# A change to a kernel

A Trainium2 kernel in Tile. Each change is traced through the code before it is run; then its result is given, and at the end why.

## The inputs

From the reference program:

~~~python
D_MODEL = 2048
BATCH = 1
SEQ = 256
DEPTH = 2
GRID_W = 64
CTX_LEN = 256
N_MIXERS = 2
MIXER_S5 = 0
MIXER_POOL = 1
S5_GROUP = 16
S5_GROUPS = D_MODEL // S5_GROUP
S5_STATE = 64
S5_DT_MIN = 0.001
S5_DT_MAX = 0.1
POOL_WINDOWS = (2, 4, 8, 16)
POOL_GROUPS = len(POOL_WINDOWS)
POOL_CH = D_MODEL // POOL_GROUPS
D_FF = ((8 * D_MODEL // 3 + 255) // 256) * 256
N_MOD = 6
RMS_EPS = 1e-6
POS_BASE = 10000.0
N_S5_LAYERS = (DEPTH + 1) // 2
N_POOL_LAYERS = DEPTH // 2
kernel_name = "hybrid_s5_pool_convffn_dit"
_drawn_inputs = setup_inputs
def setup_inputs(seed: int = 0) -> dict:
    key = jax.random.key(seed)
    ks = jax.random.split(key, 24)
    f32 = jnp.float32
    nrm = lambda k, shp: jax.random.normal(k, shp, f32)
    G, P, C = S5_GROUPS, S5_STATE, S5_GROUP
    s5_lam_re = -0.5 + 0.01 * nrm(ks[5], (N_S5_LAYERS, 2, G, P))
    s5_lam_im = math.pi * jnp.arange(P, dtype=f32) + 0.01 * nrm(ks[6], (N_S5_LAYERS, 2, G, P))
    s5_log_step = jax.random.uniform(ks[7], (N_S5_LAYERS, 2, G), f32,
                                     math.log(S5_DT_MIN), math.log(S5_DT_MAX))
    ffn_conv = 0.3 * nrm(ks[18], (DEPTH, 3, 2 * D_FF))
    ffn_conv = ffn_conv.at[:, 1].add(1.0)
    return {
        "x": nrm(ks[0], (BATCH, SEQ, D_MODEL)),
        "c": nrm(ks[1], (BATCH, D_MODEL)),
        "ctx": nrm(ks[2], (BATCH, CTX_LEN, D_MODEL)),
        "c_ctx": nrm(ks[3], (D_MODEL,)),
        "ada_w": 0.5 * D_MODEL ** -0.5 * nrm(ks[4], (DEPTH, D_MODEL, N_MOD * D_MODEL)),
        "ada_b": 0.01 * nrm(ks[8], (DEPTH, N_MOD * D_MODEL)),
        "norm_g": 1.0 + 0.05 * nrm(ks[9], (DEPTH, 4, D_MODEL)),
        "s5_lam_re": s5_lam_re,
        "s5_lam_im": s5_lam_im,
        "s5_log_step": s5_log_step,
        "s5_b_re": (2 * C) ** -0.5 * nrm(ks[10], (N_S5_LAYERS, 2, G, P, C)),
        "s5_b_im": (2 * C) ** -0.5 * nrm(ks[11], (N_S5_LAYERS, 2, G, P, C)),
        "s5_c_re": P ** -0.5 * nrm(ks[12], (N_S5_LAYERS, 2, G, C, P)),
        "s5_c_im": P ** -0.5 * nrm(ks[13], (N_S5_LAYERS, 2, G, C, P)),
        "s5_d": nrm(ks[14], (N_S5_LAYERS, D_MODEL)),
        "s5_glu_w": D_MODEL ** -0.5 * nrm(ks[15], (N_S5_LAYERS, D_MODEL, 2 * D_MODEL)),
        "pool_w": POOL_CH ** -0.5 * nrm(ks[16], (N_POOL_LAYERS, POOL_GROUPS, POOL_CH, POOL_CH)),
        "pool_scale": 1.0 + 0.1 * nrm(ks[17], (N_POOL_LAYERS, D_MODEL)),
        "ffn_up": D_MODEL ** -0.5 * nrm(ks[19], (DEPTH, D_MODEL, 2 * D_FF)),
        "ffn_conv": ffn_conv,
        "ffn_conv_b": 0.01 * nrm(ks[20], (DEPTH, 2 * D_FF)),
        "ffn_down": D_FF ** -0.5 * nrm(ks[21], (DEPTH, D_FF, D_MODEL)),
    }
def setup_inputs(seed=0):
    import zlib
    import numpy as np
    out = dict(_drawn_inputs(seed))
    spreads = {}
    factors = {'ctx': 33.248,
     'c_ctx': 36.995,
     'ada_b': 3.257,
     's5_lam_re': 64.0,
     'ffn_conv_b': 8.0,
     's5_lam_im': 3.144,
     's5_log_step': 4.293,
     's5_b_re': 4.318,
     's5_b_im': 4.399,
     's5_c_re': 4.35,
     's5_c_im': 4.344}
    for name, (base, spread) in spreads.items():
        noise = np.random.default_rng([zlib.crc32(name.encode()), seed]).standard_normal(out[name].shape)
        drawn = base * np.exp(spread * noise) if base else spread * noise
        out[name] = __import__('jax').numpy.asarray(drawn.astype(out[name].dtype))
    for name, factor in factors.items():
        out[name] = (out[name] * factor).astype(out[name].dtype)
    return out
~~~

## The kernel

This version passes the check below. Parts that the changes do not touch are left out, as marked.

~~~python
import concourse.bass as bass
from concourse import mybir
F16 = mybir.dt.float16
F32 = mybir.dt.float32
I32 = mybir.dt.int32
AF = mybir.ActivationFunctionType
OP = mybir.AluOpType
PSUM = bass.MemoryType.PSUM
DRAM = bass.MemoryType.DRAM
P = 128
NT = 16
SEQ = 256
NG = 128
HG = 64
NFF = 44
WS = 128.0
EPS = 1e-6
MAGIC = 12582912.0
C_ID, C_BO, C_ON, C_MK, C_SEL, C_E = 0, 128, 256, 384, 400, 408
C_N = C_E + 1024
Q_AB, Q_NG, Q_CB, Q_PS, Q_D, Q_C = 0, 192, 320, 496, 512, 528
Q_N = Q_C + 32
class Net:
    def __init__(self, tc, A):
        self.tc, self.nc, self.A = tc, tc.nc, A
    def tt(self, out, a, b, op):
        self.nc.vector.tensor_tensor(out=out, in0=a, in1=b, op=op)
    def mul(self, out, a, b):
        self.tt(out, a, b, OP.mult)
    def add(self, out, a, b):
        self.tt(out, a, b, OP.add)
    def sub(self, out, a, b):
        self.tt(out, a, b, OP.subtract)
    def ts(self, out, a, s1, op0, s2=None, op1=None):
        if op1 is None:
            self.nc.vector.tensor_scalar(out, a, s1, None, op0)
        else:
            self.nc.vector.tensor_scalar(out, a, s1, s2, op0, op1)
    def stt(self, out, a, s, b, op0, op1):
        self.nc.vector.scalar_tensor_tensor(out, a, s, b, op0, op1)
    def act(self, out, a, f, scale=1.0, bias=0.0):
        if isinstance(bias, float) and bias == 0.0:
            self.nc.scalar.activation(out, a, f, scale=scale)
        else:
            self.nc.scalar.activation(out, a, f, bias=bias, scale=scale)
    def copy(self, out, a, scale=1.0):
        self.act(out, a, AF.Copy, scale)
    def mm(self, out, l, r, start, stop):
        self.nc.tensor.matmul(out, l, r, start=start, stop=stop)
    def rsqrt(self, y, a, t):
        yi = y.bitcast(I32)
        ti = t.bitcast(I32)
        self.ts(ti, a.bitcast(I32), 1, OP.logical_shift_right)
        self.ts(yi, ti, -1.0, OP.mult, 1597463007.0, OP.add)
        for _ in range(3):
            self.stt(t, y, -0.5, y, OP.mult, OP.mult)
            self.mul(t, t, a)
            self.stt(y, t, 1.5, y, OP.add, OP.mult)
# ... lines 59 to 156 left out
    PART = (
# ... lines 158 to 162 left out
    def units(self):
        for i, (m, c0, n) in enumerate(self.PART[:9]):
            kn = 2048 // n
            for k in range(0, NT, kn):
                yield i, k, kn
    def feed(self, n=1):
        for _ in range(n):
            if self.todo:
                self.feed1()
    def feed1(self):
# ... lines 173 to 175 left out
        nq = n // 4
# ... lines 177 to 182 left out
        if k0 == 0:
            self.gv = self.ps_gv.tile([P, nq], F32, tag="gv", name=f"gv{part}")
# ... lines 185 to 195 left out
    def finish(self):
# ... lines 197 to 201 left out
        nq = n // 4
        nb = nq // 128
        rows = self.small.tile([P, nq], F32, tag="rows", name=f"rows{i}")
# ... lines 205 to 210 left out
        pv = self.small.tile([P, 2, 4, nb], F32, tag="pcs", name=f"pcs{i}")
        self.copy(pv, pc.rearrange("p b (r q) -> p r q b", r=2))
        self.nc.gpsimd.tensor_tensor(
            out=self.mod[:, m, :, j0 : j0 + nj].rearrange("p r (q b) -> p r q b", q=4),
            in0=pv,
            in1=ab[:, None].to_broadcast([P, 2, 4, nb]),
            op=OP.add,
        )
    def run(self, dbg=None):
        tc, nc, A = self.tc, self.nc, self.A
        self.unit = 0
        self.full = None
        self.slots = [0, 1, 2]
        self.todo = list(self.units())
        with tc.tile_pool(name="const", bufs=1) as cp, tc.manual_schedule():
            self.con = cp.tile([P, C_E], F32, name="con")
            self.par = cp.tile([P, Q_N], F32, name="par")
            self.cpad = cp.tile([P, NT, 32], F32, name="cpad")
            self.mod = cp.tile([P, 12, 2, NT], F32, name="mod")
            self.Z = cp.tile([P, 4096], F32, name="Z")
            self.st = [cp.tile([P, 2048], F32, name=f"st{i}") for i in range(4)]
            self.G = cp.tile([P, 12288], F32, name="G")
            self.X = cp.tile([P, 4096], F32, name="X")
            self.Y = cp.tile([P, 4160], F32, name="Y")
            self.WH = cp.tile([P, 4096], F32, name="WH")
            self.WL = cp.tile([P, 4096], F32, name="WL")
            zv = lambda h, j: self.Z[:, h * 2048 + j * 1024 : h * 2048 + (j + 1) * 1024].bitcast(F16).rearrange("p (k t) -> p k t", t=SEQ)
            self.zh = [zv(h, 0) for h in range(2)]
            self.zl = [zv(h, 1) for h in range(2)]
            self.one = cp.tile([P, 1], F32, name="one")
            nc.vector.memset(self.one, 1.0)
            nc.sync.dma_start(self.con, A["con"][:, :C_E])
            nc.sync.dma_start(self.par, A["par"])
            cc = self.par[:, Q_C : Q_C + 32].rearrange("p (k r) -> p k r", r=2)
            sg = cp.tile([P, NT, 2], F32, name="sg")
            self.act(sg, cc, AF.Sigmoid)
            nc.vector.memset(self.cpad, 0.0)
            self.mul(self.cpad[:, :, 0:2], sg, cc)
            self.ident = self.con[:, C_ID : C_ID + 128]
            self.ones = self.con[:, C_ON : C_ON + 128]
            self.s5(dbg)
            if dbg == "s5":
                for h in range(2):
                    nc.sync.dma_start(A["dz"][0][:, 8 * h : 8 * h + 8], self.zh[h])
                    nc.sync.dma_start(A["dz"][1][:, 8 * h : 8 * h + 8], self.zl[h])
                return
            self.main()
    def s5(self, dbg):
        tc, nc, A = self.tc, self.nc, self.A
        con, par = self.con, self.par
        with tc.tile_pool(name="s5c", bufs=1) as cp, tc.tile_pool(name="tb", bufs=2) as tb, tc.tile_pool(
            name="small", bufs=1
        ) as self.small, tc.tile_pool(name="ps_gv", bufs=1, space=PSUM) as self.ps_gv, tc.tile_pool(
            name="s5y", bufs=1, space=PSUM
        ) as pp, tc.tile_pool(name="s5tr", bufs=2, space=PSUM) as ptr, tc.tile_pool(name="dr", bufs=1, space=DRAM) as dr:
            self.ps_gc = lambda nm, nb: pp.tile([P, nb, 8], F32, tag="gc", name=nm)
# ... lines 267 to 269 left out
            Z = [self.Z[:, i * 2048 : (i + 1) * 2048] for i in range(2)]
            U = self.Y.rearrange("p (g k) -> p g k", k=64)
            Bb = self.WH[:, 0:3072].rearrange("p (v x) -> p v x", v=3)
            TA = self.WH[:, 3072:4032].rearrange("p (k v g) -> p k v g", k=5, v=3)
            scr = dr.tile([16, P, 240], F32, name="scr")
            QX = cp.tile([P, 3, 8, HG], F32, name="QX")
            QY = self.st[3][:, 0:1536].rearrange("p (v s g) -> p v s g", v=3, s=8)
            QO = cp.tile([P, 3, 8, HG], F32, name="QO")
            ab = cp.tile([P, 2, NG], F32, name="ab")
            fr = cp.tile([P, 3, NG], F32, name="fr")
            rst = cp.tile([P, 2, 32], F32, name="rst")
            ck = cp.tile([P, 4, HG], F32, name="ck")
            gsc = cp.tile([P, 4, 4], F32, name="gsc")
# ... lines 283 to 296 left out
            def pos_lo(x):
                v = x.rearrange("p g (r j) -> p (g r) j", j=8)
                self.add(v, v, pos[:, 0:256][:, :, None].to_broadcast([P, 256, 8]))
            def pos_hi(x, tab):
                v = x.rearrange("p g (r j) -> p g r j", j=8)
                self.add(v, v, tab.rearrange("p (g x) -> p g x", g=64)[:, :, None, :].to_broadcast([P, 64, 4, 8]))
            def stats(x, v):
                st = ptr.tile([P, 16, 32], F32, tag="tr", name=f"st{v}")
                for h in range(2):
                    sq = e[4 + h].rearrange("p (g k) -> p g k", k=32)
                    self.act(sq, x[:, h * 64 : (h + 1) * 64], AF.Square)
                    for k in range(4):
                        self.mm(st, con[:, C_BO : C_BO + 128], sq[:, k * 16 : (k + 1) * 16], h == 0 and k == 0, h == 1 and k == 3)
                return st
            def stats2(sts):
                a = self.small.tile([P, 2, 32], F32, name="ra")
                t = self.small.tile([P, 2, 32], F32, name="rt")
                for v in range(2):
                    nc.vector.tensor_reduce(a[:, v], sts[v].rearrange("p g k -> p k g"), mybir.AxisListType.X, OP.add)
                self.ts(a, a, EPS, OP.add)
                self.rsqrt(rst, a, t)
            def rbc(v):
                return rst[:, v][:, None, :].to_broadcast([P, 64, 32])
            def do(*gens):
                gens = list(gens)
                while gens:
                    for g in list(gens):
                        if next(g, 0) == 0:
                            gens.remove(g)
            def all_(*gens):
                for g in gens:
                    yield from g
                    yield 1
# ... lines 330 to 344 left out
            st_x = stats(xr, 1)
            self.mul(ab, ab, mg[:, None, :].to_broadcast([P, 2, NG]))
            nr, t1, t2 = w[:, 0], w[:, 1], w[:, 3]
            self.ts(nr, ab[:, 0], -1.0, OP.add)
# ... lines 349 to 362 left out
            def bbar(h, g0, g1):
                b = Bb[:, :, g0 * 16 : g1 * 16]
                v = lambda r: b[:, r].rearrange("p (g c) -> p g c", c=16)
                f = lambda r: fr[:, r, h * HG + g0 : h * HG + g1][:, :, None].to_broadcast([P, g1 - g0, 16])
                self.sub(b[:, 0], b[:, 1], b[:, 2])
                yield 1
# ... lines 369 to 379 left out
            def powers(h, pw):
                t = tb.tile([P, 2, 4, HG], F32, tag="t", name=f"pt{h}")
                self.ts(pw[:, 0:2, 0], ab[:, :, h * HG : (h + 1) * HG], 0.0, OP.add)
                n = 1
                while n < 8:
                    a = [pw[:, r, 0:n] for r in range(2)]
                    m = [pw[:, r, n - 1 : n].to_broadcast([P, n, HG]) for r in range(2)]
                    o = [pw[:, r, n : 2 * n] for r in range(2)]
                    self.mul(t[:, 0, :n], a[1], m[1])
# ... lines 389 to 398 left out
            def q_b(QB, pw):
                for lo, s in ((0, 7), (64, 0)):
                    nc.gpsimd.memset(QB[lo : lo + 64, 0, s], 0.0)
                    nc.gpsimd.memset(QB[lo : lo + 64, 1:3, s], 1.0)
                self.copy(QB[0:64, :, 0:7], pw[0:64, 1:4, 6::-1])
                self.copy(QB[64:128, :, 1:8], pw[64:128, 1:4, 0:7])
            def q_o(pw):
                self.copy(QO[0:64], pw[0:64, 1:4])
                self.copy(QO[64:128], pw[64:128, 1:4, ::-1])
            def q_a(pw):
                self.ts(TA[:, 0, 0:2], pw[:, 0:2, 7], 0.0, OP.add)
                t = self.small.tile([P, 2, HG], F32, name="qat", tag="sc1")
                for k in range(5):
                    if k < 4:
                        re, im = TA[:, k, 0], TA[:, k, 1]
                        self.mul(t[:, 0], re, re)
                        self.mul(t[:, 1], im, im)
                        self.stt(TA[:, k + 1, 1], re, 2.0, im, OP.mult, OP.mult)
                        self.sub(TA[:, k + 1, 0], t[:, 0], t[:, 1])
                    self.ts(TA[:, k, 2], TA[:, k, 1], -1.0, OP.mult)
            def gsc4(q, r, l):
                return q[:, r, :, l : l + 8].rearrange("p s g -> p g s")[:, :, :, None].to_broadcast([P, 8, 8, 16])
            def c_load(h, b):
                t = self.small.tile([P, 2, 8, 16], F32, name=f"cb{h}_{b}", tag="cb", bufs=3)
                nc.gpsimd.dma_start(t, A["c"][h * 8 + b])
                self.cb[h, b] = t
            self.cb = {}
            self.bp = {}
            def b_ops(h, b, QB, Bk, Bt):
# ... lines 428 to 430 left out
                Cz = self.small.tile([P, 4, 2, 2, 32], F32, name=f"Cz{h}_{b}", tag="Cz", bufs=2)
                nc.gpsimd.dma_start(Cz, A["cz"][h * 8 + b])
                v = [
                    Bb[:, r, l * 16 : l * 16 + 128].rearrange("p (g c) -> p g c", c=16)[:, :, None, :].to_broadcast([P, 8, 8, 16])
                    for r in range(3)
                ]
# ... lines 437 to 443 left out
            def b_turn(h, b):
                bk, bt, Cz = self.bp.pop((h, b))
                for r in range(2):
                    ps = ptr.tile([P, 8, 128], F32, tag="tr", name=f"pb{h}_{b}_{r}")
                    for g in range(8):
                        nc.tensor.transpose(ps[:, g], bk[:, r, g].rearrange("p s c -> p (s c)"), self.ident)
                    self.copy(bt[:, :, r], ps)
                lg = ptr.tile([P, 2, 512], F32, tag="tr", name=f"lg{h}_{b}")
                for e2 in range(2):
                    for r in range(2):
                        for a in range(4):
                            for dd in range(2):
                                lo = 64 * dd
                                self.mm(
                                    lg[32 * a : 32 * a + 32, dd, 0:128],
                                    Cz[lo : lo + 64, a, e2, r],
# ... lines 460 to 463 left out
                L = self.small.tile([P, 15, 16], F32, name=f"L{h}_{b}", tag="L", bufs=2)
                self.copy(L[:, 7:15].rearrange("p s c -> p (s c)"), lg[:, 1, 0:128])
                self.copy(L[:, 0:7].rearrange("p s c -> p (s c)"), lg[:, 0, 0:112])
                dm = self.small.tile([P, 2, 16], F32, name=f"dm{h}_{b}", tag="dm", bufs=2)
                i = h * 8 + b
                self.copy(dm[:, 0], lg[:, 0, 112:128])
                nc.gpsimd.tensor_scalar(dm[:, 1], con[:, C_MK : C_MK + 16], par[:, Q_D + i : Q_D + i + 1], None, OP.mult)
                for k in range(2):
                    nc.gpsimd.tensor_tensor(out=L[:, 7], in0=L[:, 7], in1=dm[:, k], op=OP.add)
                nc.gpsimd.dma_start(scr[i], L.rearrange("p s c -> p (s c)"))
            def s_unit(h, b, Bt):
                bt = Bt.rearrange("p (g r x) -> p g r x", g=8, r=2)
                for g in range(0, 8, 4):
                    G = b * 8 + g
                    ps = ptr.tile([P, 4, 2, 128], F32, tag="tr", name=f"pS{h}_{b}_{g}")
                    for i in range(4):
                        for r in range(2):
                            self.mm(ps[:, i, r], bt[:, g + i, r], U[:, G + i : G + i + 2].rearrange("p g k -> p (g k)"), True, True)
                    for lo in (0, 64):
                        for k0, n, T, o0 in ((0, 32, Sc, 0), (32, 31, Sl, 1)):
                            c0 = k0 if lo == 0 else k0 + 32 - n
                            src = ps[lo : lo + 64, :, :, c0 : c0 + n]
                            if lo:
                                src = src[:, :, :, ::-1]
                            self.copy(T[lo : lo + 64, o0 : o0 + n, :, G : G + 4].rearrange("p k r g -> p g r k"), src)
            def tree(ga, gb):
                n, st = 16, 2
                ng = gb - ga
                for lev in range(5):
# ... lines 493 to 495 left out
                    A_ = TA[:, lev, 0, ga:gb][:, None, None, :].to_broadcast([P, n, 2, ng])
                    B_ = TA[:, lev, 1:3, ga:gb][:, None].to_broadcast([P, n, 2, ng])
                    t = [tb.tile([P, n, 2, ng], F32, tag="t", name=f"tr{self.nst}_{i}") for i in range(2)]
# ... lines 499 to 507 left out
            def scan(fill, hook):
                A_ = TA[:, 0, 0][:, None, :].to_broadcast([P, 2, HG])
                for k in range(31):
                    H = Sl[:, k]
                    t1 = self.small.tile([P, 2, HG], F32, name=f"sc1_{self.nst}", tag="sc1")
                    t2 = self.small.tile([P, 2, HG], F32, name=f"sc2_{self.nst}", tag="sc2")
# ... lines 514 to 520 left out
            def o_view(b):
                k = b % 3
                return self.G[:, k * 3072 : (k + 1) * 3072].rearrange("p (v g s c) -> p v g s c", v=3, g=8, s=8)
            Mt = [m.rearrange("p (g x) -> p g x", g=16) for m in (self.X[:, 0:2048], self.st[2])]
            Mm = [m.rearrange("p (g x) -> p g x", g=8) for m in (self.X[:, 2048:3072], self.X[:, 3072:4096], e[4][:, 1024:2048])]
            Hm = [QX.rearrange("p v s g -> p (v s g)")[:, i * 768 : (i + 1) * 768].rearrange("p (g v k) -> p g v k", g=8, v=3) for i in range(2)]
            def c_ops(h, b):
                cb = self.cb.pop((h, b))
                cd = self.small.tile([P, 8, 16], F32, name=f"cd{h}_{b}", tag="cd", bufs=2)
                O = o_view(b)
                l = b * 8
                def k(r):
                    c = cd if r == 0 else cb[:, r - 1]
                    self.mul(O[:, r], c[:, :, None, :].to_broadcast([P, 8, 8, 16]), gsc4(QO, r, l))
                self.sub(cd, cb[:, 0], cb[:, 1])
                k(1)
# ... lines 537 to 542 left out
            def m_load(h, b):
                d = scr[h * 8 + b : h * 8 + b + 2].rearrange("u (g c) x -> c (u g) x", c=16)
                for s in range(8):
                    nc.scalar.dma_start(Mt[b // 2 % 2][16 * s : 16 * s + 16], d[:, :, (7 - s) * 16 : (7 - s) * 16 + 128])
            def m_turn(h, b):
                ps = ptr.tile([P, 8, 128], F32, tag="tr", name=f"pm{h}_{b}")
                for g in range(8):
                    nc.tensor.transpose(ps[:, g], Mt[b // 2 % 2][:, 8 * (b % 2) + g], self.ident)
                self.copy(Mm[b % 3], ps)
            def hist(b):
                Hs = Hm[b % 2]
                l = b * 8
                self.copy(Hs[0:64, :, 1:3], Sl[0:64, :, :, l : l + 8].rearrange("p k r g -> p g r k"))
                self.copy(Hs[64:128, :, 1:3], Sl[64:128, ::-1, :, l : l + 8].rearrange("p k r g -> p g r k"))
                nc.gpsimd.tensor_tensor(out=Hs[:, :, 0], in0=Hs[:, :, 1], in1=Hs[:, :, 2], op=OP.add)
            def y_unit(b, y):
                O, M, Hs = o_view(b), Mm[b % 3], Hm[b % 2]
                for gg in range(2):
                    g8 = 2 * (b % 4) + gg
                    for kind in (3, 1, 2, 0):
                        for q in range(4):
                            g = gg * 4 + q
                            o = y[32 * q : 32 * q + 32, g8 * 128 : g8 * 128 + 128]
                            if kind == 3:
                                self.mm(o, U[:, b * 8 + g, 32:64], M[:, g], True, False)
                            else:
                                self.mm(o, Hs[:, g, kind], O[:, kind, g].rearrange("p s c -> p (s c)"), False, kind == 0)
            def y_out(J, y):
                q = tb.tile([P, 8, 8, 16], F32, tag="t", name=f"gq{J}")
                z = tb.tile([P, 8, 8, 16], F32, tag="t", name=f"gz{J}")
                yv = y.rearrange("p (g s c) -> p s g c", g=8, s=8)
                self.act(q, yv, AF.Square)
                self.copy(z, yv)
                self.act(q, q, AF.Identity, 0.044715, self.one)
                yield 1
                self.mul(q, q, z)
                self.act(q, q, AF.Sigmoid, 1.5957691216057308)
                yield 1
                self.mul(z, z, q)
                ps = ptr.tile([P, 8, 4, 32], F32, tag="tr", name=f"pz{J}")
                for s in range(8):
                    nc.tensor.transpose(ps[:, s].rearrange("p q k -> p (q k)"), z[:, s].rearrange("p g c -> p (g c)"), self.ident)
                pv = ps.rearrange("p s q k -> p q k s")
                hi, lo = (t[:, 4 * (J % 2) : 4 * (J % 2) + 4].rearrange("p q (k s) -> p q k s", s=8) for t in (self.zh[J // 2], self.zl[J // 2]))
                self.copy(hi, pv)
                yield 1
                self.sub(lo, pv, hi)
            def columns(J, es):
                c = slice(4 * J, 4 * J + 4)
                for v in range(2):
                    self.stt(gsc[:, 2 * v], self.mod[:, 1, v, c], 1.0, par[:, Q_NG + 4 * J : Q_NG + 4 * J + 4], OP.add, OP.mult)
                    self.ts(gsc[:, 2 * v + 1], self.mod[:, 0, v, c], 0.0, OP.add)
                pk = ptr.tile([P, 8, 4, 4], F32, tag="tr", name=f"pk{J}")
                for g in range(8):
                    self.mm(pk[:, g], es[:, g], gsc, True, True)
                j = 32 * (J % 2)
                self.copy(ck[:, :, j : j + 32].rearrange("p v (g q) -> p v g q", g=8), pk.rearrange("p g v q -> p v g q"))
            def modulate(b0, b1):
                n = (b1 - b0) * 8
                for v in (0, 1):
                    sl = U[:, b0 * 8 : b1 * 8, 32 * (1 - v) : 32 * (1 - v) + 32]
                    self.mul(sl, sl, ck[:, 2 * v, b0 * 8 : b0 * 8 + n][:, :, None].to_broadcast([P, n, 32]))
                for v in (0, 1):
                    sl = U[:, b0 * 8 : b1 * 8, 32 * (1 - v) : 32 * (1 - v) + 32]
                    self.add(sl, sl, ck[:, 2 * v + 1, b0 * 8 : b0 * 8 + n][:, :, None].to_broadcast([P, n, 32]))
            def scaled(b0, b1):
                s = slice(b0 * 8, b1 * 8)
                self.mul(U[:, s, 32:64], xr[:, s], rst[:, 1][:, None, :].to_broadcast([P, (b1 - b0) * 8, 32]))
                self.mul(U[:, s, 0:32], cx[:, s], rst[:, 0][:, None, :].to_broadcast([P, (b1 - b0) * 8, 32]))
            pw = pview(e[3])
            do(bbar(0, 0, 32), powers(0, pw))
# ... lines 614 to 665 left out
            def inputs():
                self.mul(U[:, 0:HG, 0:32], rc, rbc(0))
                yield 1
                pos_hi(rx, tab)
                yield 1
                self.mul(rx, rx, rbc(1))
            es2 = tb.tile([P, 8, 128], F32, tag="t", name="es2")
            nc.gpsimd.dma_start(es2, A["con"][:, C_E:].rearrange("p (g x) -> p g x", g=8))
            def hook(h, k):
                if k % (2 + h) == 1:
                    self.feed(1)
                if k in (10, 14, 18):
                    m_turn(h, (k - 10) // 4)
                    if k == 14:
                        m_load(h, 4)
# ... lines 681 to 685 left out
            def readout(h, extra):
# ... lines 687 to 690 left out
                for b in range(8):
                    if b % 4 == 0:
                        y = pp.tile([P, 1024], F32, tag="y", name=f"y{h}_{b}")
# ... lines 694 to 708 left out
                    extra(b)
                return out
            def modulate1(j, lat):
                s, g = slice(32 * j, 32 * j + 32), [P, 32, 32]
                c = lambda v: ck[:, v, s][:, :, None].to_broadcast(g)
                if lat:
                    self.mul(rx[:, s], rx[:, s], c(0))
                    self.add(U[:, s, 32:64], rx[:, s], c(1))
                else:
                    self.mul(U[:, s, 0:32], U[:, s, 0:32], c(2))
                    self.add(U[:, s, 0:32], U[:, s, 0:32], c(3))
            Bk = [e[3], Z[1]] * 4
            bm = [e[4], e[0], e[2], e[5], e[4], e[2], e[5], e[4]]
            def extra0(b):
                if b == 0:
                    columns(2, es2)
                if b == 1:
                    self.finish()
                    columns(3, es2)
                    modulate1(0, False)
                if b == 2:
                    modulate1(1, False)
                if b == 4:
                    q_o(pw)
                    modulate1(0, True)
                if b > 5:
                    b_ops(1, b - 6, QY, Bk[b - 6], bm[b - 6])
# ... lines 736 to 742 left out
            next(out)
            modulate1(1, True)
            tr = tree(0, 32)
            for b in range(1, 8):
# ... lines 747 to 772 left out
    def main(self):
        tc, nc, A = self.tc, self.nc, self.A
        par, con = self.par, self.con
        with tc.tile_pool(name="m1", bufs=1) as mp, tc.tile_pool(name="tm", bufs=2) as tm, tc.tile_pool(
            name="mps", bufs=6, space=PSUM
        ) as mps, tc.tile_pool(name="mst", bufs=1, space=PSUM) as mst:
            x = self.X.rearrange("p (k t) -> p k t", t=SEQ)
            ym = self.Y[:, 0:4096].rearrange("p (k t) -> p k t", t=SEQ)
            ghi, glo = (self.G[:, i * 5632 : (i + 1) * 5632].bitcast(F16).rearrange("p (k t) -> p k t", t=SEQ) for i in range(2))
            acc = self.G[:, 11264:12288].rearrange("p (v t) -> p v t", v=4)
            ring = [[t[:, i * 1024 : (i + 1) * 1024].bitcast(F16) for t in (self.WH, self.WL)] for i in range(4)]
            gac = mp.tile([P, 1024], F32, name="gac")
            ring_a = [self.st[3], mp.tile([P, 2048], F32, name="ra")]
            vec = mp.tile([P, 3, NT], F32, name="vec")
            cvs = mp.tile([P, 2, 3, 88], F32, name="cvs")
# ... lines 788 to 794 left out
            def position():
                self.add(
                    x[:, 0:8].rearrange("p i (r c) -> p (i r) c", c=64),
                    x[:, 0:8].rearrange("p i (r c) -> p (i r) c", c=64),
                    pcm[:, 0:32][:, :, None].to_broadcast([P, 32, 64]),
                )
                self.add(
                    x[:, 8:16].rearrange("p i (r c) -> p i r c", c=64),
                    x[:, 8:16].rearrange("p i (r c) -> p i r c", c=64),
                    pcm[:, 32:].rearrange("p (i c) -> p i c", i=8)[:, :, None, :].to_broadcast([P, 8, 4, 64]),
                )
                self.ts(cvf, cvf, 1.0 / WS, OP.mult)
            def gate(l, n, m, s):
                q = Q_NG + (l * 4 + n) * 16
                self.stt(vec[:, 0], self.mod[:, l * 6 + m, 0], s, par[:, q : q + 16], OP.mult, OP.mult)
            def scale(l, n, m):
                q = Q_NG + (l * 4 + n) * 16
                self.stt(vec[:, 1], self.mod[:, l * 6 + m, 0], 1.0, par[:, q : q + 16], OP.add, OP.mult)
            late = []
            def gemv_out(m, q):
                yield 1
                ps = mst.tile([P, 8], F32, tag="sm", name=f"gm{m}_{q}")
                for j in range(8):
                    self.mm(ps[:, j : j + 1], gac[:, j * 128 : j * 128 + 128], self.one, True, True)
                yield 1
                c = slice(8 * q, 8 * q + 8)
                self.add(self.mod[:, m, 0, c], ps, par[:, Q_AB + m * 16 + 8 * q : Q_AB + m * 16 + 8 * q + 8])
                if q == 1:
                    self.have = m
            def gemv():
                base = self.unit
                todo = [(m, q, k) for m in range(self.have + 1, 12) for q in range(2) for k in range(0, NT, 2)]
                def load(u):
                    if u < len(todo):
                        nc.sync.dma_start(ring_a[u % 2], A["ada"][base + u])
# ... lines 830 to 845 left out
                self.rate = 0.0
                while True:
                    yield
            self.have = self.unit // 16 - 1
            self.credit = 0.0
            adv = gemv()
            def gemv_late():
                if late and next(late[0], 0) == 0:
                    late.clear()
            def need(m):
                while self.have < m:
                    if late:
                        gemv_late()
                    else:
                        next(adv)
            def some():
                self.credit += self.rate
                gemv_late()
                while self.credit >= 1.0 and not late:
                    self.credit -= 1.0
                    next(adv)
# ... lines 867 to 870 left out
            def load():
                q = self.loaded
                if q < len(pieces):
                    self.loaded += 1
                    nc.sync.dma_start(wst[q % 3][:, : pieces[q].shape[-1]], pieces[q])
            def ensure(p):
                while self.cast <= p and self.cast < len(pieces):
                    q = self.cast
                    self.cast += 1
                    n = pieces[q].shape[-1]
                    w = wst[q % 3][:, :n]
                    hi, lo = (t[:, :n] for t in ring[q % 4])
                    self.copy(hi, w, WS)
                    self.stt(lo, w, WS, hi, OP.mult, OP.subtract)
                    ready[q] = (hi, lo)
                    load()
            def take():
                self.piece += 1
                return ready.pop(self.piece - 1)
            fins = []
            def step():
                for g in list(fins):
                    if next(g, 0) == 0:
                        fins.remove(g)
            def after():
                some()
                ensure(self.piece + 3)
                step()
            def drain():
                while fins:
                    step()
                ensure(self.piece + 3)
            def prods(ps, hi, lo, vh, vl, first, last):
                self.mm(ps, hi, vh, first, False)
                self.mm(ps, hi, vl, False, False)
                self.mm(ps, lo, vh, False, last)
            def pair(ps, fin):
                for k0 in (0, 8):
                    hi, lo = (t.rearrange("p (k v n) -> p k v n", k=8, v=2) for t in take())
                    for v in range(2):
                        for k in range(8):
                            prods(ps[v], hi[:, k, v], lo[:, k, v], uh(k0 + k), ul(k0 + k), k0 + k == 0, k0 + k == NT - 1)
                    if k0:
                        fins.append(fin)
                    after()
            msx = mp.tile([P, 2], F32, name="msx")
            def sums(n, i, ps, sq, s):
                self.nq += 1
                q = acc if i == 0 else tm.tile([P, 4, SEQ], F32, tag="q", name=f"q{self.nq}")
                self.act(ym[:, i], ps, AF.Copy, s)
                self.act(q[:, 0], ps, AF.Square, sq)
                if n > 1:
                    self.act(q[:, 2], ym[:, i], AF.Square)
                if n == 4:
                    self.act(q[:, 3], x[:, i], AF.Square)
                yield 1
                if n > 1:
                    self.stt(q[:, 1], ym[:, i], 2.0, x[:, i], OP.mult, OP.mult)
                if i == NT - 1:
                    self.last_q = q
                elif i:
                    self.add(acc[:, 0:n], acc[:, 0:n], q[:, 0:n])
            self.nq = 0
            def rsqrt2(y, a, t):
                self.ts(t.bitcast(I32), a.bitcast(I32), 1, OP.logical_shift_right)
                self.ts(y.bitcast(I32), t.bitcast(I32), -1.0, OP.mult, 1597463007.0, OP.add)
                c = lambda v, i: v[:, i : i + 1]
                for k in (3.0, 12.0, 768.0):
                    for i in range(2):
                        self.ts(c(t, i), c(y, i), c(a, i), OP.mult, c(y, i), OP.mult)
                    for i in range(2):
                        self.stt(c(y, i), c(t, i), -k, c(y, i), OP.add, OP.mult)
            def norms(n):
                self.nq += 1
                def total(t, nm):
                    ps = mst.tile([P, 4, 2], F32, tag="sm", name=f"{nm}{self.nq}")
                    for v in range(n - 1, -1, -1):
                        for hf in range(2):
                            self.mm(ps[:, v, hf : hf + 1], t[:, v, hf * 128 : hf * 128 + 128], self.ones[:, 0:1], True, True)
                    return ps[:, 0:n]
                sm = tm.tile([P, 4, 2], F32, tag="sa", name=f"sa{self.nq}")
                r = tm.tile([P, 2], F32, tag="r", name=f"r{self.nq}")
                w = tm.tile([P, 2, 2], F32, tag="rw", name=f"rw{self.nq}")
                t = tm.tile([P, 2, 2], F32, tag="rt", name=f"rt{self.nq}")
                bc = mst.tile([P, 2, SEQ], F32, tag="bc", name=f"bc{self.nq}")
                dg = tm.tile([P, 2, 2, 128], F32, tag="dg", name=f"dg{self.nq}", bufs=1)
                for g in fins[:-1]:
                    for _ in g:
                        pass
                self.ts(sm[:, 0:n], total(acc, "pa"), 0.0, OP.add)
                self.ts(sm[:, 0], sm[:, 0], EPS, OP.add)
                if n == 4:
                    self.ts(sm[:, 3], sm[:, 3], EPS, OP.add)
                drain()
                self.add(sm[:, 0:n], sm[:, 0:n], total(self.last_q, "pq"))
                if n == 4:
                    self.ts(msx, sm[:, 3], 0.0, OP.add)
                def spread(v):
                    for hf in range(2):
                        self.ts(dg[:, v, hf], self.ident, w[:, v, hf : hf + 1], OP.mult, -0.25, OP.mult)
                    for hf in range(2):
                        self.mm(bc[:, v, hf * 128 : hf * 128 + 128], self.ones, dg[:, v, hf], True, True)
                c = lambda v, i: v[:, i : i + 1]
                rsqrt2(w[:, 0], sm[:, 0], t[:, 0])
                spread(0)
                if n == 1:
                    return bc
                self.ts(r, w[:, 0], -1.0 / 8192.0, OP.mult)
                for i in range(2):
                    self.ts(c(t[:, 0], i), c(sm[:, 2], i), c(r, i), OP.mult, c(sm[:, 1], i), OP.add)
                for i in range(2):
                    self.ts(c(msx, i), c(t[:, 0], i), c(r, i), OP.mult, c(msx, i), OP.add)
                rsqrt2(w[:, 1], msx, t[:, 1])
                spread(1)
                return bc
            def chain(bc, sh):
                parts = [(0, 1), (1, 2)] + [(i, i + 2) for i in range(2, NT, 2)]
                tl = {}
                def op_t(a, b):
                    self.mul(ym[:, a:b], ym[:, a:b], bc[:, 0][:, None, :].to_broadcast([P, b - a, SEQ]))
                def op_x(a, b):
                    self.add(x[:, a:b], x[:, a:b], ym[:, a:b])
                def op_r(a, b):
                    t = tm.tile([P, 2, SEQ], F32, tag="u", name=f"u{self.nq}_{a}", bufs=3)
                    tl[a] = t
                    self.mul(t[:, : b - a], x[:, a:b], bc[:, 1][:, None, :].to_broadcast([P, b - a, SEQ]))
                    for i in range(a, b):
                        self.act(t[:, i - a], t[:, i - a], AF.Identity, vec[:, 1, i : i + 1], sh[:, i : i + 1])
                    self.copy(self.zh[a // 8][:, a % 8 : a % 8 + b - a], t[:, : b - a])
                def op_lo(a, b):
                    s = slice(a % 8, a % 8 + b - a)
                    self.sub(self.zl[a // 8][:, s], tl.pop(a)[:, : b - a], self.zh[a // 8][:, s])
                op_t(*parts[0])
                for s, ab in enumerate(parts):
                    op_x(*ab)
                    if s + 1 < len(parts):
                        op_t(*parts[s + 1])
                    op_r(*ab)
                    if s:
                        op_lo(*parts[s - 1])
                        yield parts[s - 1][1]
                op_lo(*parts[-1])
                yield NT
            def glu_fin(i, ps):
                sg = tm.tile([P, SEQ], F32, tag="sg", name=f"sg{i}")
                y = tm.tile([P, SEQ], F32, tag="y", name=f"y{i}")
                self.act(sg, ps[1], AF.Sigmoid, 1.0 / WS)
                self.stt(y, ps[0], 1.0 / WS, sg, OP.mult, OP.mult)
                yield 1
                yield from sums(4, i, y, 1.0, vec[:, 0, i : i + 1])
            def glu_job(i):
                ps = [mps.tile([P, SEQ], F32, tag="mm", name=f"pg{i}_{v}") for v in range(2)]
                pair(ps, glu_fin(i, ps))
            def up_fin(l, i, pv):
                h = tm.tile([P, 2, SEQ], F32, tag="hc", name=f"hc{l}_{i}")
                sg = tm.tile([P, SEQ], F32, tag="sg", name=f"sf{l}_{i}")
                c = lambda v: v * NFF + i
                cv = lambda k, v: cvs[:, l, k, c(v) : c(v) + 1]
                for v in range(2):
                    self.act(h[:, v], pv[v], AF.Identity, cv(1, v), par[:, Q_CB + l * 88 + c(v) : Q_CB + l * 88 + c(v) + 1])
                for v in range(2):
                    self.stt(h[:, v, 1:SEQ], pv[v][:, 0 : SEQ - 1], cv(0, v), h[:, v, 1:SEQ], OP.mult, OP.add)
                for v in range(2):
                    self.stt(h[:, v, 0 : SEQ - 1], pv[v][:, 1:SEQ], cv(2, v), h[:, v, 0 : SEQ - 1], OP.mult, OP.add)
                yield 1
                self.act(sg, h[:, 1], AF.Silu)
                self.mul(h[:, 0], h[:, 0], sg)
                yield 1
                self.copy(ghi[:, i], h[:, 0])
                self.sub(glo[:, i], h[:, 0], ghi[:, i])
            def up_first(l, bc, sh):
# ... lines 1042 to 1044 left out
                pv = [mps.tile([P, SEQ], F32, tag="mm", name=f"pf{l}_{v}") for v in range(4)]
                k = 0
                for done in chain(bc, sh):
                    while k < done:
                        if k % 8 == 0:
# ... lines 1050 to 1060 left out
            def up_job(l, i):
                ps = [mps.tile([P, SEQ], F32, tag="mm", name=f"pu{l}_{i}_{v}") for v in range(2)]
                pair(ps, up_fin(l, i, ps))
            def down_job(l, j):
                ps = mps.tile([P, SEQ], F32, tag="mm", name=f"pd{l}_{j}")
                for f0 in (0, 16, 32):
# ... lines 1067 to 1077 left out
                    after()
            def ffn(l, bc, rates):
                self.rate = rates[0]
                up_first(l, bc, self.mod[:, l * 6 + 3, 0])
                for i in range(2, NFF):
                    up_job(l, i)
                self.rate = rates[1]
                for j in range(NT):
                    if j == NT - 2:
                        self.rate = 0.0
                    down_job(l, j)
            def pooling(bc):
# ... lines 1090 to 1096 left out
                self.mul(vec[:, 2], vec[:, 2], par[:, Q_PS : Q_PS + 16])
                out = chain(bc, self.mod[:, 6, 0])
                done = 0
                def first(g):
# ... lines 1101 to 1105 left out
                    pv = [mps.tile([P, 512], F32, tag="mm", name=f"pp{g}_{h}") for h in range(2)]
                    for k in range(4):
                        for h in range(2):
                            s = slice(h * 128, h * 128 + 128)
                            a, b = uh(4 * g + k)[:, s], ul(4 * g + k)[:, s]
                            self.mm(pv[h], a, hi[:, k], k == 0, False)
                            self.mm(pv[h], b, hi[:, k], False, False)
                            self.mm(pv[h], a, lo[:, k], False, k == 3)
                    for h in range(2):
                        self.copy(vt[:, h], pv[h], 1.0 / WS)
                def second(g):
                    vt = vts[g]
                    for o in range(4):
                        ps = mps.tile([P, SEQ], F32, tag="mm", name=f"py{g}_{o}")
                        for h in range(2):
                            self.mm(ps, vt[:, h, o * 128 : o * 128 + 128], band[:, h, g], h == 0, h == 1)
                        i = g * 4 + o
                        fins.append(sums(3, i, ps, par[:, Q_PS + i : Q_PS + i + 1], vec[:, 2, i : i + 1]))
                        if i < NT - 1:
                            step()
                first(0)
                first(1)
                first(2)
                second(0)
                first(3)
                for g in range(1, 4):
                    second(g)
                    ensure(self.piece + g)
            half = lambda a: [a[:, :2048], a[:, 2048:]]
            def ffn_pieces(l):
                u = A["up"]
                a, b = half(u[l, 0]), half(u[l, 1])
                pieces.extend([a[0], b[0], a[1], b[1]])
                for i in range(2, NFF):
                    pieces.extend(half(u[l, i]))
                for j in range(NT):
                    d = A["down"][l, j]
                    pieces.extend([d[:, 0:2048], d[:, 2048:4096], d[:, 4096:5632]])
# ... lines 1144 to 1152 left out
            position()
            gate(0, 1, 2, 1.0)
            self.rate = 1.4
            for i in range(NT):
                if i == NT - 3:
                    self.rate = 0.0
                glu_job(i)
            need(4)
            scale(0, 2, 4)
            bc = norms(4)
            ffn(0, bc, (1.35, 1.4))
            need(7)
            scale(1, 0, 1)
            bc = norms(3)
            pooling(bc)
            need(10)
            scale(1, 2, 4)
            bc = norms(3)
            ffn(1, bc, (0.5, 0.5))
            bc = norms(1)
            for i in range(0, NT, 2):
                self.mul(ym[:, i : i + 2], ym[:, i : i + 2], bc[:, 0][:, None, :].to_broadcast([P, 2, SEQ]))
                self.add(x[:, i : i + 2], x[:, i : i + 2], ym[:, i : i + 2])
                nc.sync.dma_start(A["out"][:, i : i + 2], x[:, i : i + 2])
def prep(inputs):
    import numpy as np
    f = {k: np.asarray(v) for k, v in inputs.items()}
    D = {}
    col = lambda a: np.moveaxis(a.reshape(a.shape[:-1] + (-1, 128)), -1, 0)
    gam = np.arange(128).reshape(4, 4, 8).transpose(0, 2, 1).reshape(128)
    def ck(a):
        return a.reshape(32, 8, 128, 16)[:, :, gam].transpose(1, 3, 2, 0).reshape(128, 128, 32)
    x = f["x"][0]
    D["xck"] = ck(x)
    D["cck"] = ck(f["ctx"][0])
    D["xcm"] = x.reshape(256, 16, 128).transpose(2, 1, 0)
    quarter = 512
    om = (1.0 / (np.float32(10000.0) ** (np.arange(quarter, dtype=np.float32) / np.float32(quarter)))).astype(np.float32)
    def enc(n):
        a = np.arange(n, dtype=np.float32)[:, None] * om[None]
        return np.concatenate([np.sin(a), np.cos(a)], -1).astype(np.float32)
    er, ec = enc(4), enc(64)
    r_ck = np.broadcast_to(er.T.reshape(64, 16, 4)[gam[:64]].transpose(1, 0, 2)[None], (8, 16, 64, 4)).reshape(128, 256)
# ... lines 1196 to 1250 left out
    D["pool"] = f["pool_w"][0].reshape(4, 4, 128, 512).transpose(0, 2, 1, 3).reshape(4, 128, 2048)
    return {k: np.ascontiguousarray(v, np.float32) for k, v in D.items()}
def kernel(**inputs):
    import numpy as np
    import concourse.bacc as bacc
    import concourse.tile as tile
    from concourse.bass_utils import run_bass_kernel_spmd
    nc = bacc.Bacc("TRN2", target_bir_lowering=False, num_devices=1)
    arrays = prep(inputs)
    A = {k: nc.dram_tensor(k, v.shape, mybir.dt.from_np(v.dtype), kind="ExternalInput").ap() for k, v in arrays.items()}
    A["out"] = nc.dram_tensor("out_0_dram", (128, 16, 256), F32, kind="ExternalOutput").ap()
# ... lines 1262 to 1264 left out
    o = r.results[0]["out_0_dram"]
    return np.ascontiguousarray(o.transpose(2, 1, 0)).reshape(1, 256, 2048)
~~~

## The check

Each version is built for the chip and then run in the instruction-level simulator with its race detector on. The run must end, and the outputs must be finite and agree with the reference within bounds. A version can fail by a data race, a semaphore race, a deadlock, NaN or inf, wrong values, a read of memory that it has not written, or a refusal by the build. The simulator fills memory that was never written with NaN and refuses most reads of bytes that still belong to an earlier tile. Tile gives a tile its slot at its first write; tiles of one tag take their slots in the order in which the code first writes them, while other ready work may be reordered; a deadlock over slots is found when the kernel is built. The race detector takes semaphore waits and drains, with what follows from them, as order. Queue order serves between TensorE's matmuls and transposes, except in the row-tile case below; on another engine it does not order a compute instruction's write after an earlier compute instruction's read, whatever the distance. It also counts as data races, when nothing orders them, two engines on one PSUM bank and 32-partition quadrant, reads included; two matmuls from different row tiles of one tiling mode into one bank and quadrant; and two Pool instructions in which different Q7 cores both read or both write the same 16 partitions, the cores being counted from each operand's start partition. A wait on an engine's compute instruction covers its earlier compute instructions. Most reads of SBUF or PSUM bytes last written under another tensor's name are refused, padding included.

## Change 1, to the kernel above

~~~diff
--- before.py
+++ after.py
@@ -568,17 +568,10 @@
                             else:
                                 self.mm(o, Hs[:, g, kind], O[:, kind, g].rearrange("p s c -> p (s c)"), False, kind == 0)
             def y_out(J, y):
-                q = tb.tile([P, 8, 8, 16], F32, tag="t", name=f"gq{J}")
                 z = tb.tile([P, 8, 8, 16], F32, tag="t", name=f"gz{J}")
-                yv = y.rearrange("p (g s c) -> p s g c", g=8, s=8)
-                self.act(q, yv, AF.Square)
-                self.copy(z, yv)
-                self.act(q, q, AF.Identity, 0.044715, self.one)
-                yield 1
-                self.mul(q, q, z)
-                self.act(q, q, AF.Sigmoid, 1.5957691216057308)
-                yield 1
-                self.mul(z, z, q)
+                self.act(z, y.rearrange("p (g s c) -> p s g c", g=8, s=8), AF.Gelu_apprx_tanh)
+                yield 1
+                yield 1
                 ps = ptr.tile([P, 8, 4, 32], F32, tag="tr", name=f"pz{J}")
                 for s in range(8):
                     nc.tensor.transpose(ps[:, s].rearrange("p q k -> p (q k)"), z[:, s].rearrange("p g c -> p (g c)"), self.ident)
@@ -942,39 +935,37 @@
                         self.stt(c(y, i), c(t, i), -k, c(y, i), OP.add, OP.mult)
             def norms(n):
                 self.nq += 1
-                def total(t, nm):
-                    ps = mst.tile([P, 4, 2], F32, tag="sm", name=f"{nm}{self.nq}")
+                ps = mst.tile([P, 4, 2], F32, tag="sm", name=f"pa{self.nq}")
+                def total(t, first):
                     for v in range(n - 1, -1, -1):
                         for hf in range(2):
-                            self.mm(ps[:, v, hf : hf + 1], t[:, v, hf * 128 : hf * 128 + 128], self.ones[:, 0:1], True, True)
-                    return ps[:, 0:n]
+                            self.mm(ps[:, v, hf : hf + 1], t[:, v, hf * 128 : hf * 128 + 128], self.ones[:, 0:1], first, not first)
                 sm = tm.tile([P, 4, 2], F32, tag="sa", name=f"sa{self.nq}")
                 r = tm.tile([P, 2], F32, tag="r", name=f"r{self.nq}")
                 w = tm.tile([P, 2, 2], F32, tag="rw", name=f"rw{self.nq}")
                 t = tm.tile([P, 2, 2], F32, tag="rt", name=f"rt{self.nq}")
-                bc = mst.tile([P, 2, SEQ], F32, tag="bc", name=f"bc{self.nq}")
+                bc = [mst.tile([P, SEQ], F32, tag=f"bc{v}", name=f"bc{v}_{self.nq}") for v in range(2)]
                 dg = tm.tile([P, 2, 2, 128], F32, tag="dg", name=f"dg{self.nq}", bufs=1)
                 for g in fins[:-1]:
                     for _ in g:
                         pass
-                self.ts(sm[:, 0:n], total(acc, "pa"), 0.0, OP.add)
-                self.ts(sm[:, 0], sm[:, 0], EPS, OP.add)
+                total(acc, True)
+                drain()
+                total(self.last_q, False)
+                self.ts(sm[:, 0], ps[:, 0], EPS, OP.add)
                 if n == 4:
-                    self.ts(sm[:, 3], sm[:, 3], EPS, OP.add)
-                drain()
-                self.add(sm[:, 0:n], sm[:, 0:n], total(self.last_q, "pq"))
-                if n == 4:
-                    self.ts(msx, sm[:, 3], 0.0, OP.add)
+                    self.ts(msx, ps[:, 3], EPS, OP.add)
                 def spread(v):
                     for hf in range(2):
                         self.ts(dg[:, v, hf], self.ident, w[:, v, hf : hf + 1], OP.mult, -0.25, OP.mult)
                     for hf in range(2):
-                        self.mm(bc[:, v, hf * 128 : hf * 128 + 128], self.ones, dg[:, v, hf], True, True)
+                        self.mm(bc[v][:, hf * 128 : hf * 128 + 128], self.ones, dg[:, v, hf], True, True)
                 c = lambda v, i: v[:, i : i + 1]
                 rsqrt2(w[:, 0], sm[:, 0], t[:, 0])
                 spread(0)
                 if n == 1:
                     return bc
+                self.ts(sm[:, 1:3], ps[:, 1:3], 0.0, OP.add)
                 self.ts(r, w[:, 0], -1.0 / 8192.0, OP.mult)
                 for i in range(2):
                     self.ts(c(t[:, 0], i), c(sm[:, 2], i), c(r, i), OP.mult, c(sm[:, 1], i), OP.add)
@@ -987,13 +978,13 @@
                 parts = [(0, 1), (1, 2)] + [(i, i + 2) for i in range(2, NT, 2)]
                 tl = {}
                 def op_t(a, b):
-                    self.mul(ym[:, a:b], ym[:, a:b], bc[:, 0][:, None, :].to_broadcast([P, b - a, SEQ]))
+                    self.mul(ym[:, a:b], ym[:, a:b], bc[0][:, None, :].to_broadcast([P, b - a, SEQ]))
                 def op_x(a, b):
                     self.add(x[:, a:b], x[:, a:b], ym[:, a:b])
                 def op_r(a, b):
                     t = tm.tile([P, 2, SEQ], F32, tag="u", name=f"u{self.nq}_{a}", bufs=3)
                     tl[a] = t
-                    self.mul(t[:, : b - a], x[:, a:b], bc[:, 1][:, None, :].to_broadcast([P, b - a, SEQ]))
+                    self.mul(t[:, : b - a], x[:, a:b], bc[1][:, None, :].to_broadcast([P, b - a, SEQ]))
                     for i in range(a, b):
                         self.act(t[:, i - a], t[:, i - a], AF.Identity, vec[:, 1, i : i + 1], sh[:, i : i + 1])
                     self.copy(self.zh[a // 8][:, a % 8 : a % 8 + b - a], t[:, : b - a])
@@ -1171,7 +1162,7 @@
             ffn(1, bc, (0.5, 0.5))
             bc = norms(1)
             for i in range(0, NT, 2):
-                self.mul(ym[:, i : i + 2], ym[:, i : i + 2], bc[:, 0][:, None, :].to_broadcast([P, 2, SEQ]))
+                self.mul(ym[:, i : i + 2], ym[:, i : i + 2], bc[0][:, None, :].to_broadcast([P, 2, SEQ]))
                 self.add(x[:, i : i + 2], x[:, i : i + 2], ym[:, i : i + 2])
                 nc.sync.dma_start(A["out"][:, i : i + 2], x[:, i : i + 2])
 def prep(inputs):
~~~

### Trace

1. The diff in order.
 - `y_out`: drops the `q` tile of tag `"t"` and the Square/Identity/Sigmoid/multiply chain. One `self.act(z, y..., AF.Gelu_apprx_tanh)` reads the PSUM tile `y` and writes `z`; both yields stay.
 - `norms`, sums: one tile `ps` `[P, 4, 2]` of tag `"sm"` is made at the top. `total(t, first)` runs with `start=first, stop=not first`, and is called for `acc` and then for `self.last_q`.
 - `norms`, broadcast: `bc` was one `[P, 2, SEQ]` tile of tag `"bc"`. It becomes a list of two `[P, SEQ]` tiles of tags `"bc0"` and `"bc1"` in `mst`.
 - `norms`, reads: `sm[:, 0]`, `msx` and `sm[:, 1:3]` are now taken directly from `ps`.
 - `spread`, `chain` and the final loop: `bc[:, v]` becomes `bc[v]`.

2. The Gelu line. Is the operand legal? `y` is PSUM with 1024 fp32 per partition, viewed as `p s g c`; `z` is `[P, 8, 8, 16]` fp32 in SBUF. The Trainium skill's PSUM page lets ScalarE read PSUM, and the removed `self.copy(z, yv)` had the same operand shapes.
 The value computed before was z·sigmoid(1.5957691·(z + 0.044715·z³)), which is the tanh form of gelu, so the function matches. The skill's ScalarE page names `gelu_apprx_tanh` as a separate function in its own set. The generator still has two yields before the transposes, so `do` and the readout see the same number of turns. Whether `readout` depends on more is in left-out lines.

3. Slots after the removal of `q`. Tag `"t"` in `tb` has two slots. Each `y_out` now takes one instead of two, and `z` is first written by the activation and last read by the transposes. Fewer tiles in a rotating tag add no new holder. `self.one` is still used by `gemv_out`. Closed.

4. PSUM in `s5`. `ps_gv` holds one bank for `"gv"`. In `pp`, `"gc"` takes one bank and `"y"` takes 1024 fp32 = 4 KiB, two banks. In `ptr`, `"tr"` of `[P, 8, 128]` is 4 KiB, two banks, times two buffers, four in all. The total is 1 + 1 + 2 + 4 = 8 of 8 banks. The diff leaves it alone, and these pools close before `main` opens its own.

5. PSUM in `main`, before the change. The pools open with `name="mps", bufs=6, space=PSUM` and `name="mst", bufs=1, space=PSUM`.
 - `mps` has one tag, `"mm"`. Its largest tile is `[P, 512]` F32 (`pp{g}_{h}`), which is 2048 bytes, one bank. Six buffers make 6 banks.
 - `mst` had `"sm"`: `[P, 8]` and `[P, 4, 2]`, 32 bytes, padded to one bank. It had `"bc"`: `[P, 2, SEQ]` = 512 fp32 = 2048 bytes, exactly one bank.
 The old total is 6 + 1 + 1 = 8 banks, the full 16 KiB per partition.

6. PSUM in `main`, after the change. `tag=f"bc{v}"` for `v` in 0, 1 makes two tags.
 - `"mm"`: 6 × 2048 = 12288 bytes.
 - `"sm"`: 2048 bytes after padding.
 - `"bc0"`: `[P, 256]` F32 = 1024 bytes, padded to 2048.
 - `"bc1"`: the same, 2048.
 The sum is 12288 + 3 × 2048 = 18432 bytes, 9 banks, against 16384 bytes and 8 banks. Could the two 1 KiB halves share one bank? A PSUM tile is padded to a bank and two live tiles never share one. Tags are what share slots, and these are different tags.
 Could some bank be given back? No hunk touches `bufs=6` or the shapes of `"mm"`, and `"sm"` is still used by `gemv_out` and `norms`. The two pools stay open through the whole of `main`. Nothing printed frees the ninth bank.
 Both tags are really used: `spread(0)` writes `bc[0]` in every call, and `spread(1)` writes `bc[1]` for `n` of 4 and 3. The request therefore exceeds the memory, and that appears at build time.

7. Accumulation in `ps`, taken for `n == 4`. `total(acc, True)` issues `v` = 3, 2, 1, 0 with `hf` = 0, 1: eight matmuls into eight different columns of one bank, all with `start=True`. The Trainium skill's PSUM page says that such a matmul clears the written bits of the whole 2 KiB bank over the quadrants it writes, while the data stay.
 - Trip 1 writes (3, 0) and sets its bit.
 - Trip 2 writes (3, 1), which clears the bit of (3, 0).
 - A middle trip, (1, 0), clears the bits of everything before it.
 - The last, (0, 1), leaves only its own bit set.
 Then `total(self.last_q, False)` runs with `start=False`. Column (3, 0) has its bit clear, so it overwrites: the sum over `acc` is lost. The same holds for every column up to (0, 0). Only (0, 1) adds.

8. Consequence by those bits alone. For tokens 0 to 127 the mean square comes from channel tile 15 alone, roughly a sixteenth of the true sum, so `rsqrt2` returns about four times too much. For tokens 128 to 255, `sm[:, 0]` is full but columns 1 to 3 hold only tile 15.
 Is a NaN reachable through `msx`? It is then a sum over one tile of x² + 2·r·x·y + r²·y², a square plus EPS, so the values stay finite. The old code closed each group with `True, True` and added the two totals in SBUF, which step 7's change removes.

9. Remaining places. Reads of `ps` by VectorE have one PSUM input each and fp32 elements, which is legal. `ps[:, 3]` is read only for `n == 4`, when `v = 3` was written, and `ps[:, 1:3]` only after the `n == 1` return. `bc[1]` is read by `op_r` only, after an `n` of 4 or 3.
 Tag `"sm"` has one slot, now held across `drain()`. `drain` calls `step` and `ensure`, neither of which calls `gemv_late` in the printed lines, so no `gemv_out` tile comes in between.

10. Weighing. Two faults stand. The ninth bank of step 6 is independent of any schedule and is met while the kernel is being built, because the old layout already used all eight banks. The cleared written bits of step 7 are certain too, but they need a run. The build comes first, so the forecast is a refusal for lack of PSUM space, with step 7's fault as the next thing behind it.

Verdict before the run: the build refuses it (chance of passing: 2 in 100).

### Result

The version was refused by the build.

~~~text
ValueError: Not enough space for pool "mst" with 6 kb per partition, max_allocated=0 in MemoryType.PSUM. There was 2 banks left
  Pool allocated at kernel.py:771
  line 1254, in kernel: Net(tc, A).run()
  line 225, in run: with tc.tile_pool(name="const", bufs=1) as cp, tc.manual_schedule():
~~~

## Trying a fix

Step 6 found this: "mst" needs 6 kb for "sm", "bc0" and "bc1", while six "mm" banks leave 2 banks. Both broadcasts must share one 2048-byte tile, leaving `bufs=6` alone. Step 7's fault is mended too: only the first matmul into `ps` may start.

~~~diff
--- before.py
+++ after.py
@@ -940,10 +940,11 @@
                     for v in range(n - 1, -1, -1):
                         for hf in range(2):
-                            self.mm(ps[:, v, hf : hf + 1], t[:, v, hf * 128 : hf * 128 + 128], self.ones[:, 0:1], first, not first)
+                            self.mm(ps[:, v, hf : hf + 1], t[:, v, hf * 128 : hf * 128 + 128], self.ones[:, 0:1], first and v == n - 1 and hf == 0, not first)
                 sm = tm.tile([P, 4, 2], F32, tag="sa", name=f"sa{self.nq}")
                 r = tm.tile([P, 2], F32, tag="r", name=f"r{self.nq}")
                 w = tm.tile([P, 2, 2], F32, tag="rw", name=f"rw{self.nq}")
                 t = tm.tile([P, 2, 2], F32, tag="rt", name=f"rt{self.nq}")
-                bc = [mst.tile([P, SEQ], F32, tag=f"bc{v}", name=f"bc{v}_{self.nq}") for v in range(2)]
+                bcs = mst.tile([P, 2, SEQ], F32, tag="bc", name=f"bc{self.nq}")
+                bc = [bcs[:, v] for v in range(2)]
                 dg = tm.tile([P, 2, 2, 128], F32, tag="dg", name=f"dg{self.nq}", bufs=1)
                 for g in fins[:-1]:
~~~

`main` now needs 6 + 1 + 1 = 8 banks. One start clears the written bits of the `ps` bank; the other `acc` matmuls then overwrite their columns, and the `last_q` matmuls add. Both broadcasts hold complete values, so sharing a bank loses nothing. The remaining risks are the unchanged `Gelu_apprx_tanh` call, hidden until now by the build error, and the `"sm"` slot held across `drain`. Neither shows a fault in the printed lines. Chance of passing: 82 in 100.

The patched version stopped with an error in the simulator.

~~~text
RuntimeError: I-6131: start=False matmul into pa16_6109 outside an open accumulation group in that PSUM bank (none started, already stopped, or the data belongs to another group): missing start=True?
~~~

### A second try, on top of the first

The run shows that the build refusal is gone. The first try's patch for step 7 fell short, and the fault in the `ps` groups now shows. In I-6131 a `start=False` matmul into `pa16_6109` finds no open group in its bank. `pa16` is the `ps` of the first `norms`. There only column (3, 0) was started. The other `acc` matmuls used `start=False`, `stop=False` on columns that no start had written, and the first `last_q` matmul then stopped (3, 0) with seven columns unfinished. The message does not say which of these matmuls is I-6131. A repair must finish each column's group before another starts: `acc` with start, then `last_q` with stop. `self.last_q` is set only in `drain()`, so both matmuls must follow it.

~~~diff
--- before.py
+++ after.py
@@ -937,8 +937,9 @@
                 self.nq += 1
                 ps = mst.tile([P, 4, 2], F32, tag="sm", name=f"pa{self.nq}")
-                def total(t, first):
+                def total():
                     for v in range(n - 1, -1, -1):
                         for hf in range(2):
-                            self.mm(ps[:, v, hf : hf + 1], t[:, v, hf * 128 : hf * 128 + 128], self.ones[:, 0:1], first and v == n - 1 and hf == 0, not first)
+                            for q, first in ((acc, True), (self.last_q, False)):
+                                self.mm(ps[:, v, hf : hf + 1], q[:, v, hf * 128 : hf * 128 + 128], self.ones[:, 0:1], first, not first)
                 sm = tm.tile([P, 4, 2], F32, tag="sa", name=f"sa{self.nq}")
                 r = tm.tile([P, 2], F32, tag="r", name=f"r{self.nq}")
@@ -951,7 +952,6 @@
                     for _ in g:
                         pass
-                total(acc, True)
                 drain()
-                total(self.last_q, False)
+                total()
                 self.ts(sm[:, 0], ps[:, 0], EPS, OP.add)
                 if n == 4:
~~~

Each column is now started by `acc` and stopped by `last_q` before the next start. A later start clears bits but leaves finished data, as with the successive column groups of `y_unit`. The last `sums` generator never changes `acc`, so moving its read behind `drain()` is safe. PSUM stays at 8 banks, and `ps` is now first written after `drain()`. What remains is small: the numerical bounds with both sums added in PSUM, and left-out lines. Chance of passing: 92 in 100.

The patched version passed the check.

The run confirms the 8 banks and the column-by-column sums in the simulator, not on a chip. The patch cures both faults. It gives up the split of `bc` over two banks and the `acc` sums ahead of `drain()`.

Five claims go too far. "Only the first matmul into `ps` may start" is false: the passing patch starts every column. "A repair must finish each column's group" names one form that passes; the runs do not show that it is the only one. "Both broadcasts must share" and "both matmuls must follow it" name choices: other layouts are possible. With "sharing a bank loses nothing", values survive, but the bank separation is lost.

## Why change 1 failed

One rule decides the refusal. The Trainium skill's PSUM page gives eight 2 KiB banks per partition, and Tile pads each PSUM tile to whole banks; without `offset=`, slots are shared only within a tag. One `"bc"` tag had protected this, since its tile filled exactly one bank.

A second rule, which the refused build never reached, is on the same page: `first_mm` clears the written bits of the whole bank over the written quadrants. The old `True, True` per column, with the totals added in SBUF, left no group open across another start. By those bits alone the first try's single start would add correctly; the simulator also wants an open group.

On a chip. The build refuses this version, so no program exists and nothing reaches a chip.

The trace in hindsight. The forecast was right, and step 6 decided it. The message's three banks for `mst` also settle the doubt whether left-out lines add another `mst` tag: none does. Steps 2 and 9 leave `readout` and other left-out lines open; the refusal did not test them, and the passing run shows no fault there.

Steps 7 and 8 were not run with the flags as changed. The first try altered those flags and met the simulator's group rule instead, so the wrong norms of step 8 were never observed. The patched version has neither fault: each column gets its `acc` matmul with start and then its `last_q` matmul with stop, both after `drain()`.

To carry over. When one PSUM tile is split into several tags, count banks rather than bytes: each slot of a tag pads to whole 2 KiB banks, and the sum over the pools open together must stay within eight. When several sums share a bank and quadrant, let no start fall on another sum that is still open; finishing one column's group before starting the next is one way that passes the simulator. Groups in different quadrants of a bank are independent.
